# Final RMS norm tail: five output column cuts, and the gain multiply split by row block with the second block's part moved into the closing loop

A Trainium2 kernel in raw Bass, reviewed for correctness before it was run.

## The reference

~~~python
import jax, jax.numpy as jnp
from jax import lax
import numpy as np
D_MODEL = 2048
BATCH = 1
SEQ = 256
DEPTH = 1
CHUNK = 64
HEAD_DIM = 64
N_HEADS_SWA = 16
N_KV_SWA = 4
N_HEADS_FOX = 16
WINDOW = 128
WINDOW_CHUNKS = WINDOW // CHUNK
Q_BLOCK = 128
ROPE_THETA = 10000.0
D_FF = 5632
CONV_W = 3
EPS = 1e-5
NEG_INF = -1e30
MIX_WIDTH = (N_HEADS_SWA + N_HEADS_FOX) * HEAD_DIM
SWA_Q = N_HEADS_SWA * HEAD_DIM
SWA_KV = N_KV_SWA * HEAD_DIM
FOX_W = N_HEADS_FOX * HEAD_DIM
IN_SPLITS = (SWA_Q, SWA_KV, SWA_KV, FOX_W, FOX_W, FOX_W, N_HEADS_FOX)
IN_WIDTH = SWA_Q + 2 * SWA_KV + 3 * FOX_W + N_HEADS_FOX
kernel_name = "hymba_swa_sink_fox_convffn"
def rms_norm(x, g):
    xf = x.astype(jnp.float32)
    y = xf * lax.rsqrt(jnp.mean(xf * xf, axis=-1, keepdims=True) + EPS)
    return (y * g.astype(jnp.float32)).astype(x.dtype)
def rope(x, pos):
    half = HEAD_DIM // 2
    inv_freq = 1.0 / (ROPE_THETA ** (jnp.arange(half, dtype=jnp.float32) * (2.0 / HEAD_DIM)))
    ang = pos.astype(jnp.float32)[:, None] * inv_freq[None, :]
    cos = jnp.cos(ang)[None, :, None, :]
    sin = jnp.sin(ang)[None, :, None, :]
    xf = x.astype(jnp.float32)
    x1, x2 = xf[..., :half], xf[..., half:]
    out = jnp.concatenate([x1 * cos - x2 * sin, x2 * cos + x1 * sin], axis=-1)
    return out.astype(x.dtype)
def swa_sink_attention(q, k, v, sinks):
    B, S = q.shape[0], q.shape[1]
    NC = S // CHUNK
    G = N_HEADS_SWA // N_KV_SWA
    qc = q.reshape(B, NC, CHUNK, N_KV_SWA, G, HEAD_DIM)
    kc = k.reshape(B, NC, CHUNK, N_KV_SWA, HEAD_DIM)
    vc = v.reshape(B, NC, CHUNK, N_KV_SWA, HEAD_DIM)
    def shift_chunks(a, j):
        return jnp.pad(a, ((0, 0), (j, 0), (0, 0), (0, 0), (0, 0)))[:, :NC]
    shifts = list(range(WINDOW_CHUNKS - 1, -1, -1))
    kb = jnp.concatenate([shift_chunks(kc, j) for j in shifts], axis=2)
    vb = jnp.concatenate([shift_chunks(vc, j) for j in shifts], axis=2)
    key_shift = jnp.asarray(np.repeat(np.array(shifts), CHUNK))
    valid = jnp.arange(NC)[:, None] >= key_shift[None, :]
    scale = 1.0 / float(np.sqrt(HEAD_DIM))
    s = jnp.einsum('bnqhgd,bnkhd->bnhgqk', qc, kb).astype(jnp.float32) * scale
    s = jnp.where(valid[None, :, None, None, None, :], s, NEG_INF)
    sink = sinks.astype(jnp.float32).reshape(N_KV_SWA, G)[None, None, :, :, None, None]
    m = jnp.maximum(jnp.max(s, axis=-1, keepdims=True), sink)
    p = jnp.exp(s - m)
    denom = jnp.sum(p, axis=-1, keepdims=True) + jnp.exp(sink - m)
    w = (p / denom).astype(v.dtype)
    o = jnp.einsum('bnhgqk,bnkhd->bnqhgd', w, vb)
    return o.reshape(B, S, N_HEADS_SWA * HEAD_DIM)
def forgetting_attention(q, k, v, log_f):
    B, S = q.shape[0], q.shape[1]
    NB = S // Q_BLOCK
    F = jnp.cumsum(log_f, axis=1).transpose(0, 2, 1)
    kt = k.transpose(0, 2, 1, 3)
    vt = v.transpose(0, 2, 1, 3)
    qb = q.reshape(B, NB, Q_BLOCK, N_HEADS_FOX, HEAD_DIM).transpose(1, 0, 3, 2, 4)
    Fq = F.reshape(B, N_HEADS_FOX, NB, Q_BLOCK).transpose(2, 0, 1, 3)
    key_pos = jnp.arange(S)
    scale = 1.0 / float(np.sqrt(HEAD_DIM))
    def block(args):
        qi, Fqi, i = args
        s = jnp.einsum('bhqd,bhkd->bhqk', qi, kt).astype(jnp.float32) * scale
        s = s + Fqi[..., None] - F[:, :, None, :]
        qpos = i * Q_BLOCK + jnp.arange(Q_BLOCK)
        mask = key_pos[None, :] <= qpos[:, None]
        s = jnp.where(mask[None, None], s, NEG_INF)
        p = jax.nn.softmax(s, axis=-1).astype(vt.dtype)
        return jnp.einsum('bhqk,bhkd->bhqd', p, vt)
    out = lax.map(block, (qb, Fq, jnp.arange(NB)))
    return out.transpose(1, 0, 3, 2, 4).reshape(B, S, N_HEADS_FOX * HEAD_DIM)
def conv_gated_ffn(h, w_up, conv_w, conv_b, w_down):
    S = h.shape[1]
    u = h @ w_up
    up = jnp.pad(u, ((0, 0), (CONV_W - 1, 0), (0, 0)))
    c = conv_b + sum(up[:, j:j + S] * conv_w[j] for j in range(CONV_W))
    gate, val = c[..., :D_FF], c[..., D_FF:]
    return (jax.nn.silu(gate) * val) @ w_down
def setup_inputs(seed: int = 0) -> dict:
    key = jax.random.key(seed)
    ks = jax.random.split(key, 14)
    f32 = jnp.float32
    x = jax.random.normal(ks[0], (BATCH, SEQ, D_MODEL), f32)
    norm_mix = 1.0 + 0.02 * jax.random.normal(ks[1], (DEPTH, D_MODEL), f32)
    w_in = jax.random.normal(ks[2], (DEPTH, D_MODEL, IN_WIDTH), f32) * D_MODEL ** -0.5
    sinks = 0.5 * jax.random.normal(ks[3], (DEPTH, N_HEADS_SWA), f32)
    b_f = jax.random.uniform(ks[4], (DEPTH, N_HEADS_FOX), f32, 1.0, 5.0)
    w_o = jax.random.normal(ks[5], (DEPTH, MIX_WIDTH, D_MODEL), f32) * MIX_WIDTH ** -0.5
    norm_ffn = 1.0 + 0.02 * jax.random.normal(ks[6], (DEPTH, D_MODEL), f32)
    w_up = jax.random.normal(ks[7], (DEPTH, D_MODEL, 2 * D_FF), f32) * D_MODEL ** -0.5
    conv_w = jax.random.normal(ks[8], (DEPTH, CONV_W, 2 * D_FF), f32) * CONV_W ** -0.5
    conv_b = 0.01 * jax.random.normal(ks[9], (DEPTH, 2 * D_FF), f32)
    w_down = jax.random.normal(ks[10], (DEPTH, D_FF, D_MODEL), f32) * D_FF ** -0.5
    norm_final = 1.0 + 0.02 * jax.random.normal(ks[11], (D_MODEL,), f32)
    return {"x": x, "norm_mix": norm_mix, "w_in": w_in, "sinks": sinks, "b_f": b_f,
            "w_o": w_o, "norm_ffn": norm_ffn, "w_up": w_up, "conv_w": conv_w,
            "conv_b": conv_b, "w_down": w_down, "norm_final": norm_final}
def reference(x, norm_mix, w_in, sinks, b_f, w_o, norm_ffn, w_up, conv_w, conv_b, w_down, norm_final):
    B, S = x.shape[0], x.shape[1]
    pos = jnp.arange(S)
    split_at = [int(v) for v in np.cumsum(IN_SPLITS)[:-1]]
    for l in range(DEPTH):
        h = rms_norm(x, norm_mix[l])
        proj = h @ w_in[l]
        qa, ka, va, qf, kf, vf, f_logit = jnp.split(proj, split_at, axis=-1)
        qa = rope(qa.reshape(B, S, N_HEADS_SWA, HEAD_DIM), pos)
        ka = rope(ka.reshape(B, S, N_KV_SWA, HEAD_DIM), pos)
        va = va.reshape(B, S, N_KV_SWA, HEAD_DIM)
        out_a = swa_sink_attention(qa, ka, va, sinks[l])
        qf = qf.reshape(B, S, N_HEADS_FOX, HEAD_DIM)
        kf = kf.reshape(B, S, N_HEADS_FOX, HEAD_DIM)
        vf = vf.reshape(B, S, N_HEADS_FOX, HEAD_DIM)
        log_f = jax.nn.log_sigmoid(f_logit.astype(jnp.float32) + b_f[l].astype(jnp.float32))
        out_b = forgetting_attention(qf, kf, vf, log_f)
        mixed = jnp.concatenate([out_a, out_b], axis=-1)
        x = x + mixed @ w_o[l]
        h = rms_norm(x, norm_ffn[l])
        x = x + conv_gated_ffn(h, w_up[l], conv_w[l], conv_b[l], w_down[l])
    return rms_norm(x, norm_final)
_drawn_inputs = setup_inputs
def setup_inputs(seed=0):
    import zlib
    import numpy as np
    out = dict(_drawn_inputs(seed))
    spreads = {}
    factors = {'norm_mix': 5.78, 'sinks': 8.0, 'norm_ffn': 3.85, 'conv_b': 8.0, 'norm_final': 2.909}
    for name, (base, spread) in spreads.items():
        noise = np.random.default_rng([zlib.crc32(name.encode()), seed]).standard_normal(out[name].shape)
        drawn = base * np.exp(spread * noise) if base else spread * noise
        out[name] = __import__('jax').numpy.asarray(drawn.astype(out[name].dtype))
    for name, factor in factors.items():
        out[name] = (out[name] * factor).astype(out[name].dtype)
    return out
~~~

## The kernel before

This version passed the check below.

Parts that the change does not touch are left out, as marked.

~~~python
import numpy as np
import concourse.bass as bass
from concourse import mybir
from contextlib import ExitStack
F32 = mybir.dt.float32
R32 = mybir.dt.float32r
ALU = mybir.AluOpType
ACT = mybir.ActivationFunctionType
AX = mybir.AxisListType
P = 128
D = 2048
S = 256
KB = D // P
MT = S // P
HD = 64
NKV = 4
NH = 16
F = 5632
FB = F // P
EPS = 1e-5
QSCALE = HD ** -0.5
COL_QA, COL_KA, COL_VA = 0, 1024, 1280
COL_QF, COL_KF, COL_VF, COL_F = 1536, 2560, 3584, 4608
RING = 4
WARM = 9
WARM_AGAIN = 6
LEAD = 3
TILE = 1024
VA_COLS = 256 + NH
SLOT = 4 * VA_COLS
QUADS = 4
UP_PAIRS = FB // 4
QUAD_STEPS = 8
UP_DVE_STEPS = 10
GROUPS = D // 512
DOWN_TILES = FB // 2
T_QUAD = 8
QUAD_TILES = 16
VALUE_TILES = tuple(range(12, 16))
T_WO = T_QUAD + QUADS * QUAD_TILES
PAIRS = KB // 2
T_UP = T_WO + GROUPS * PAIRS
UP_TILES = 8
T_DOWN = T_UP + UP_PAIRS * 2 * UP_TILES
OUT_CUTS = (0, 448, 896, 1536, D)
LAST = RING
SUM_KT = tuple(range(4, 14))
PLAIN_KT = tuple(kt for kt in range(DOWN_TILES) if kt not in SUM_KT)
SUMS_AFTER = ((9, 10, 11, 13, 14, 15, 17, 18, 19, 20), (4, 5, 7, 8, 9, 10, 12, 13, 14, 15))
EXTRA = 2
COMBINE = {0: (0,), 1: (1, 2), 2: (3,), 3: (4,)}
A11, A21, A12, A22 = (0, 0), (0, 1), (1, 0), (1, 1)
S2, S4, S3, S1 = range(4)
def down_plan():
    plan = []
    for g in range(2):
        for i, (half, kt) in enumerate((half, kt) for half in range(2) for kt in PLAIN_KT):
            plan.append((g, "plain", half, kt))
            if i in SUMS_AFTER[g]:
                plan += [(g, "sums", part, SUM_KT[SUMS_AFTER[g].index(i)]) for part in range(4)]
    return plan
DOWN = down_plan()
DOWN_END = len(DOWN)
T_END = T_DOWN + DOWN_END
GROUP_END = [max(t for t, d in enumerate(DOWN) if d[0] == g) + 1 for g in range(2)]
SUMS_END = [max(t for t, d in enumerate(DOWN) if d[0] == g and d[1] == "sums") + 1 for g in range(2)]
def sums_index(t):
    return sum(1 for d in DOWN[:t] if d[1] == "sums" and d[2] == 0)
def raw_slot(t):
    return t % RING if t < 4 * RING else (t - 3 * RING) % (RING + EXTRA)
def raw_before(t):
    return [s for s in range(t) if raw_slot(s) == raw_slot(t)]
def slot_loads(t):
    slot = raw_slot(t)
    return (T_DOWN // RING * 16 + (32 if slot % 2 == 0 else 0) if slot < RING else 0) + 16 * (len(raw_before(t)) + 1)
TSUMS = 2 * len(SUM_KT)
TSUM_TURNS = TSUMS // 2
TURN_DMAS = 10
assert TSUMS % 2 == 0
def turn_tile(turn, k):
    first, last = T_WO + 8, T_DOWN - 2
    return first + (turn * TURN_DMAS + k) * (last - first) // (TSUM_TURNS * TURN_DMAS)
WO_ORDER = [(0, 0), (0, 1), (0, 2), (0, 4), (0, 5), (0, 6), (1, 0), (1, 1), (1, 2), (1, 4),
            (1, 5), (0, 3), (0, 7), (1, 6), (1, 3), (1, 7)] + [(n, p) for n in (2, 3) for p in range(PAIRS)]
WO_LAST = [max(s for s, (g, _) in enumerate(WO_ORDER) if g == n) for n in range(GROUPS)]
WO_FIRST = [min(s for s, (g, _) in enumerate(WO_ORDER) if g == n) for n in range(GROUPS)]
BLOCK = 32
SIDE = P // BLOCK
PARTS_A, PARTS_F, PARTS_Y = 16 * SIDE, 2 * 16 * SIDE, 16 * SIDE
WO_TILES = len(WO_ORDER)
MOVES = {0: (0, 5), 1: (5, 9), 2: (9, 13), 3: (13, SIDE * SIDE)}
SUMS_AHEAD = 6
def step_of(j, v, per, c):
    return j * (2 * per) + (v * per + c)
Y_TURNED = 4
Y_OUT = LEAD + RING
NEXT = QUAD_TILES
PE_SCORES = 13
SOFTMAX = 14
DVE_NORM_A = 15
ACT_EXP = {15: 0, NEXT: 1}
DVE_NORM = {NEXT: 0, NEXT + 1: 1}
TURN_A = NEXT
TURN = {NEXT + 1: 0, NEXT + 2: 1}
OUT_A = TURN_A + LEAD + RING
OUT = {s + LEAD + RING: p for s, p in TURN.items()}
PE_VALUES = NEXT + 7
EVACUATE = NEXT + 8
JOIN_VALUES = NEXT
BIAS = 10
PARTED = (0, 2)
# ... lines 112 to 134 left out
def program(nc, x, norm_mix, w_in, sinks, b_f, w_o, norm_ffn, w_up, conv_w, conv_b, w_down, norm_final,
            ident_c, tri_c, mask_b_c, cos_c, sin_c, out):
    ctx = ExitStack()
    with ctx:
        sbuf = Sbuf(nc)
        sb = sbuf.place
        def ps(name, shape):
            return ctx.enter_context(nc.psum_tensor(name, shape, F32))
        def sem(name):
            return ctx.enter_context(nc.semaphore(name))
        raw = sb("raw", [P, RING, SLOT])
        split = sb("split", [P, RING, 2, SLOT], R32)
        hi, lo = split[:, :, 0], split[:, :, 1]
        nat = sb("nat", [P, MT, D])
        act_at = sbuf.cursor
        act_split = sb("act_split", [P, KB, 2, S], R32)
# ... lines 151 to 209 left out
        sbuf.cursor = region_end
        gfin = sb("gfin", [P, D])
        raw_4 = sb("raw_4", [P, TILE])
        assert sbuf.cursor <= top
# ... lines 214 to 240 left out
        d_x = [sem(f"d_x{i}") for i in range(4)]
        d_id, d_nrm, d_cnv, d_cst, d_tab, d_gf, d_out = (sem(n) for n in (
            "d_id", "d_nrm", "d_cnv", "d_cst", "d_tab", "d_gf", "d_out"))
        hi_done, lo_done, mm_done = sem("hi_done"), sem("lo_done"), sem("mm_done")
        hi_part, lo_part = sem("hi_part"), sem("lo_part")
# ... lines 246 to 267 left out
        s_fp, shi_s, slo_s, first_s, comb_s = (sem(n) for n in (
            "s_fp", "shi_s", "slo_s", "first_s", "comb_s"))
        z_s, zsq_s, z_tot, z_root, z_rms, fin_a, fin_d, part_s, last_s = (sem(n) for n in (
            "z_s", "zsq_s", "z_tot", "z_root", "z_rms", "fin_a", "fin_d", "part_s", "last_s"))
        seeded_s = sem("seeded_s")
        t13_dram = nc.dram_tensor("t13_dram", (TSUMS, P, TILE), F32).ap()
        t42_dram = nc.dram_tensor("t42_dram", (TSUMS, P, TILE), F32).ap()
        nft_dram = nc.dram_tensor("nft_dram", (NH, S), F32).ap()
        r2_dram = nc.dram_tensor("r2_dram", (MT, SIDE, BLOCK), F32).ap()
# ... lines 277 to 308 left out
        root3 = small[:, 18:20]
        r3 = small[:, 20:22]
        ss2 = small[:, 28:36].rearrange("p (m g) -> p m g", m=2)
        tot2 = small[:, 36:38]
# ... lines 313 to 321 left out
        def _(sp):
            def load_x(c):
                for m in range(MT):
                    sp.dma_start(nat[:, m, c * 512:(c + 1) * 512],
                                 x[0, m * P:(m + 1) * P, c * 512:(c + 1) * 512]).then_inc(d_x[c], 16)
            def load(t, slot, dst, src):
# ... lines 328 to 373 left out
            def y_out(s):
                if s in WO_LAST:
                    n = WO_LAST.index(s)
                    sp.wait_ge(yturn_s, n + 1)
                    for a in range(SIDE):
                        c0 = n % 2 * 1024 + a * 256
                        sp.dma_start(flat[:, c0:c0 + 256],
                                     prob_t[a * BLOCK:(a + 1) * BLOCK, n % 2 * 1024:(n % 2 + 1) * 1024].rearrange(
                                         "p (b x) -> p b x", b=SIDE)).then_inc(d_y[n % 2], 16)
            def up_loads(j, first):
                for v in range(2):
                    for kt in range(UP_TILES):
                        load(step_of(j, v, UP_TILES, T_UP + kt), kt % RING, wide(raw, kt % RING),
                             wup[kt][:, :, bass.ds(j * 512 + v * F, 512)])
                        if first and v == 0:
                            y_out(WO_TILES + kt - Y_OUT)
            for s, (n, pair) in enumerate(WO_ORDER):
                load(T_WO + s, s % RING, wide(raw, s % RING), wo[pair][:, :, n * 512:(n + 1) * 512])
                attention(s + NEXT, QUADS - 1)
                y_out(s - Y_OUT)
            up_loads(0, True)
            with sp.Fori(1, UP_PAIRS) as j:
                up_loads(j, False)
            for t, (g, kind, part, kt) in enumerate(DOWN):
                if t < RING:
                    sp.wait_ge(lo_done, T_DOWN + t - (RING - 1))
                elif raw_before(t):
                    sp.wait_ge(lo_done, T_DOWN + raw_before(t)[-1] + 1)
                else:
                    sp.wait_ge(glo_s, UP_PAIRS)
                dst = down_raw(t)[:, 0:TILE]
                if kind == "plain" or part == 0:
                    sp.dma_start(dst.rearrange("p (c n) -> p c n", c=2),
                                 wdn[kt][:, :, (2 * g + part) * 512:(2 * g + part + 1) * 512]).then_inc(d_w[raw_slot(t)], 16)
                elif part == 1:
                    sp.dma_start(dst[:, 512:TILE], wdn[kt][:, 1, (2 * g + 1) * 512:(2 * g + 2) * 512]).then_inc(d_w[raw_slot(t)], 16)
                else:
                    j = sums_index(t - part)
                    sp.wait_ge(tsum_s, j + 1)
                    sp.dma_start(dst, (t13_dram, t42_dram)[part - 2][j]).then_inc(d_w[raw_slot(t)], 16)
            for m in range(MT):
                for k in (2, 0, 1, 3):
                    if k == 1 and m == 1:
                        continue
                    if k < 2:
                        sp.wait_ge(fin_a, 2 * m + k + 1)
                    else:
                        sp.wait_ge(fin_d, 2 * m + k - 1)
                    cols = slice(OUT_CUTS[k], OUT_CUTS[k + 1])
                    sp.dma_start(out[0, m * P:(m + 1) * P, cols], nat[:, m, cols]).then_inc(d_out, 16)
            sp.wait_ge(d_out, 128)
        @block.gpsimd
        def _(pool):
            pool.memset(ones[:], 1.0).then_inc(ones_s, 1)
            pool.wait_ge(d_x[1], 32)
            for j in range(3):
                pool.dma_start(rows[0:2 * FB, 1 + j], conv_w[0, j].rearrange("(b p) -> b p", p=P)).then_inc(d_cnv, 16)
            pool.dma_start(rows[0:2 * FB, 4], conv_b.rearrange("a (b p) -> (a b) p", p=P)).then_inc(d_cnv, 16)
            for dst, src in ((nsink[:, 0], sinks[0].partition_broadcast(P)), (nsink[:, 1], sinks[0].partition_broadcast(P)), (bf_b[:], b_f[0].partition_broadcast(P))):
                pool.dma_start(dst, src).then_inc(d_cst, 16)
            for c in range(4):
                pool.wait_ge(d_x[c], 32)
            def weights(j):
                g = j // len(SUM_KT)
                return wdn[SUM_KT[j % len(SUM_KT)]], slice(g * TILE, (g + 1) * TILE), slice(g * TILE + 512, (g + 1) * TILE)
            def one_at_a_time(turn, step, i):
                if 5 * turn + step > 0:
                    pool.wait_ge(t_done[i], 16 * (5 * turn + step))
                pool.wait_ge(mm_done, turn_tile(turn, 2 * step + i))
            def sums_ready(turn):
                for i in range(2):
                    pool.wait_ge(t_done[i], 16 * 5 * (turn + 1))
                    if 2 * turn + i > 0:
                        pool.wait_ge(tsum_s, 2 * turn + i)
                    pool.memset(small[:, 94:95], 0.0).then_inc(tsum_s, 1)
            def weight_sums(turn):
                for i in range(2):
                    j = 2 * turn + i
                    w, both, right = weights(j)
                    one_at_a_time(turn, 0, i)
                    pool.dma_start(t13_dram[j], w[:, 0, both]).then_inc(t_done[i], 16)
                for i in range(2):
                    j = 2 * turn + i
                    w, both, right = weights(j)
                    one_at_a_time(turn, 1, i)
                    pool.dma_start(t42_dram[j], w[:, 1, both]).then_inc(t_done[i], 16)
                for i in range(2):
                    j = 2 * turn + i
                    w, both, right = weights(j)
                    one_at_a_time(turn, 2, i)
                    pool.dma_start(t13_dram[j].rearrange("p (c n) -> p c n", c=2), w[:, :, right],
                                   accum_op=ALU.add).then_inc(t_done[i], 16)
# ... lines 466 to 494 left out
            pool.wait_ge(z_s, 8)
            pool.dma_start(gfin[:], norm_final.partition_broadcast(P)).then_inc(d_gf, 16)
        @block.scalar
        def _(act):
# ... lines 499 to 522 left out
            def square(m):
                for c in range(4):
                    act.wait_ge(d_x[c], 32)
                if m > 0:
                    st.wait()
                st.done(act.activation(flat[:, 0:D], nat[:, m, :], ACT.Square, accum_out=ss1[:, m:m + 1]))
            act.wait_ge(cst_t, 1)
            act.activation(cst[:, 0:2 * KB], pj[:, 3, 0:2 * KB], ACT.Copy).then_inc(cst_c, 1)
# ... lines 531 to 582 left out
            def attention(s, q):
# ... lines 584 to 589 left out
                if s in ACT_EXP:
                    p = ACT_EXP[s]
                    act.wait_ge(negmax_s, q * 2 + (p + 1))
                    for t, (c0, c1) in enumerate(((0, 128), (128, 384))):
                        for h in range(2):
                            pr = prob_f[:, p, h, c0:c1]
                            ins = act.activation(pr, pr, ACT.Exp, bias=stat_f[:, p, 0, 2 * t + h:2 * t + h + 1],
                                                 accum_out=stat_f[:, p, 1, 2 * t + h:2 * t + h + 1])
# ... lines 598 to 654 left out
            def y_squares(n):
                if n > 0:
                    act.wait_ge(ysq_s, MT * n)
                for m in range(MT):
                    act.wait_ge(y_s, 2 * n + m + 1)
                    act.activation(ysq[:, m], nat[:, m, n * 512:(n + 1) * 512], ACT.Square,
                                   accum_out=ss2[:, m, n:n + 1]).then_inc(ysq_s, 1)
            def y_hi_turned(n):
# ... lines 663 to 735 left out
            def squares(n):
                if n > 0:
                    act.wait_ge(zsq_s, n)
                for m in range(MT):
                    act.wait_ge(z_s, 2 * n + (m + 5))
                    ins = act.activation(z_gain[:, m], nat[:, m, n * 512:(n + 1) * 512], ACT.Square,
                                         accum_out=ss3[:, m, n:n + 1])
                ins.then_inc(zsq_s, 1)
# ... lines 744 to 786 left out
            for m in range(MT):
                if m == 0:
                    act.wait_ge(z_s, 2 * 3 + 5)
                else:
                    act.wait_ge(last_s, 2)
                z = (nat[:, 0, 3 * 512:D], p8)[m]
                act.activation(gfin[:, m * 512:(m + 1) * 512], z, ACT.Square, accum_out=ss3[:, m, 3:4]).then_inc(zsq_s, 1)
                act.wait_ge(zsq_s, 4 + m)
                act.activation(root3[:, m:m + 1], ss3[:, m, 3:4], ACT.Sqrt, bias=part3[:, m:m + 1],
                               scale=1.0 / D).then_inc(z_root, 1)
                act.wait_ge(z_rms, m + 4)
                for c0, c1 in zip(OUT_CUTS[0:2], OUT_CUTS[1:3]):
                    act.activation(nat[:, m, c0:c1], nat[:, m, c0:c1], ACT.Copy, scale=r3[:, m:m + 1]).then_inc(fin_a, 1)
            act.wait_ge(fin_a, 4)
            act.dma_start(out[0, P:2 * P, OUT_CUTS[1]:OUT_CUTS[2]], nat[:, 1, OUT_CUTS[1]:OUT_CUTS[2]]).then_inc(d_out, 16)
        @block.vector
        def _(dve):
# ... lines 804 to 822 left out
            def input_lo(c):
                dve.wait_ge(xhi, c + 1)
                dve.scalar_tensor_tensor(act_lo[:, c], x_banks[c][:, 0:S], g1[:, c:c + 1],
                                         act_hi[:, c].bitcast(F32), ALU.mult, ALU.subtract).then_inc(xlo, 1)
            dve.memset(small[:, 92:93], 0.0).then_inc(z_s, 4)
            dve.memset(eps, EPS).then_inc(pad_s, 1)
# ... lines 829 to 844 left out
            dve.wait_ge(d_cst, 48)
            dve.tensor_scalar(nsink[:], nsink[:], -1.0, None, ALU.mult).then_inc(nsink_s, 1)
            split_lo(6, 2)
            for c in range(12, 16):
# ... lines 849 to 854 left out
            for m in range(MT):
                dve.tensor_scalar(diag[:, m], ident[:], r1c[:, m:m + 1], None, ALU.mult).then_inc(diag_done, 1)
            dve.wait_ge(d_tab, 64)
            dve.tensor_copy(tri[:], tri_f[:]).then_inc(tri_s, 1)
# ... lines 859 to 862 left out
            def rope(dst, scale):
                st.done(dve.scalar_tensor_tensor(rope_a[:], rope_a[:], scale,
                                                 cos_r[:].unsqueeze(1).broadcast_to([P, 2, S]), ALU.mult, ALU.mult))
                st.done(dve.tensor_tensor(swap[:], swap[:], sin_r[:].unsqueeze(1).broadcast_to([P, 2, S]), ALU.mult))
                st.wait()
                return dve.tensor_tensor(dst[:], rope_a[:], swap[:], ALU.add)
            split_lo(T_QUAD, 0)
            dve.wait_ge(evac_a, 1)
            for m in range(MT):
                st.done(dve.scalar_tensor_tensor(fg[:, 0, m], pj[:, m, 256:VA_COLS], r1c[:, m:m + 1],
                                                 bf_b[:], ALU.mult, ALU.add))
            st.wait()
            dve.scalar_tensor_tensor(fg[:, 1], fg[:, 0], -1.0, fg[:, 0], ALU.mult, ALU.max).then_inc(f_abs, 1)
            st.done(dve.tensor_scalar(fg[:, 4], fg[:, 0], 0.0, None, ALU.min))
            split_lo(T_QUAD + 1, 1)
            split_lo(T_QUAD + 2, 2)
# ... lines 879 to 886 left out
            dve.wait_ge(r1b_done, 1)
            dve.tensor_tensor(cos_r[:], cos_t[:], r1b[:], ALU.mult).then_inc(trig_s, 1)
            dve.tensor_tensor(sin_r[:], sin_t[:], r1b[:], ALU.mult).then_inc(trig_s, 1)
            dve.wait_ge(trig_s, 2)
            def turn_quarters(part):
# ... lines 892 to 895 left out
            def attention(s, q):
# ... lines 897 to 905 left out
                for p in range(2) if s == SOFTMAX else ():
# ... lines 907 to 909 left out
                    bias = key_bias[:, bass.ds(q * 4, 4), :]
                    for t, (c0, c1) in enumerate(((0, 128), (128, 384))):
                        for h in range(2):
                            i = 2 * p + h
                            ins = dve.scalar_tensor_tensor(prob_f[:, p, h, c0:c1], fox_banks[p][h][:, c0:c1],
                                                           fq[:, t, i:i + 1], bias[:, i, c0:c1], ALU.add, ALU.add)
                    ins.then_inc(read_s, 1)
                    dve.wait_ge(read_s, q * 2 + (p + 1))
                    for t, (c0, c1) in enumerate(((0, 128), (128, 384))):
                        ins = dve.tensor_reduce(stat_f[:, p, 0, 2 * t:2 * t + 2], prob_f[:, p, :, c0:c1], AX.X, ALU.max,
                                                negate=True)
                    ins.then_inc(negmax_s, 1)
                if s == DVE_NORM_A:
# ... lines 923 to 927 left out
                    dve.tensor_tensor(prob_a, prob_a, stat_a[:, 4].unsqueeze(2).broadcast_to([P, 8, P]),
                                      ALU.mult).then_inc(proba_s, 1)
                if s == JOIN_VALUES:
                    dve.wait_ge(evac_a, q + 2)
                    for m in range(MT):
                        ins = dve.scalar_tensor_tensor(vf[:, m], pj[:, 2 + m, 0:S], r1c[:, m:m + 1], vf[:, m], ALU.mult, ALU.add)
                    ins.then_inc(vf_s, 1)
                if s == TURN_A:
                    dve.wait_ge(proba_s, q + 1)
                    turn_quarters(0)
                if s in DVE_NORM:
# ... lines 939 to 941 left out
                    st.wait()
                    for t, (c0, c1) in enumerate(((0, 128), (128, 384))):
                        pr = prob_f[:, p, :, c0:c1]
                        ins = dve.tensor_tensor(pr, pr, stat_f[:, p, 2, 2 * t:2 * t + 2].unsqueeze(2).broadcast_to([P, 2, c1 - c0]),
                                                ALU.mult)
                    ins.then_inc(prob_s, 1)
                if s in TURN:
# ... lines 949 to 957 left out
            def quad(j, attend):
                for s in range(QUAD_TILES):
                    if s in (8, 12):
                        pair, dst, scale = (1, kf, 1.0) if s == 8 else (0, qf, QSCALE)
                        join_halves(pair, dst, j * 3 + (3 if s == 8 else 4))
                        dve.scalar_tensor_tensor(dst[:], dst[:], scale, r1b[:].unsqueeze(1).broadcast_to([P, 2, S]), ALU.mult,
                                                 ALU.mult).then_inc(kq_s, 1)
                    split_lo(j * QUAD_TILES + (T_QUAD + s + LEAD), (s + LEAD) % RING, s + LEAD in VALUE_TILES)
                    if s == 4:
# ... lines 967 to 994 left out
            def make_y(n):
                for m in range(MT):
                    cols = nat[:, m, n * 512:(n + 1) * 512]
                    dve.tensor_tensor(cols, wo_banks[n % 2][m], cols, ALU.add).then_inc(y_s, 1)
            def turn_y(n):
                dve.wait_ge(y_s, 2 * n + 2)
                for m in range(MT):
                    rows = nat[:, m, n * 512:(n + 1) * 512].rearrange("p (k i b) -> p b k i", k=4, b=SIDE)
                    cols = prob_t[:, n % 2 * 1024:(n % 2 + 1) * 1024].rearrange(
                        "p (b k m i) -> p b k m i", b=SIDE, k=4, m=MT)[:, :, :, m]
                    ins = dve.transpose(cols, rows)
                ins.then_inc(yturn_s, 1)
            def y_lo_turned(n):
                for b in range(4):
                    k = 4 * n + b
                    dve.wait_ge(yhi_s, k + 1)
                    dve.scalar_tensor_tensor(act_lo[:, k].rearrange("p (a x) -> p a x", a=SIDE),
                                             y_turned[n % 2][:, b], g2[:, k:k + 1],
                                             act_hi[:, k].rearrange("p (a x) -> p a x", a=SIDE).bitcast(F32),
                                             ALU.mult, ALU.subtract).then_inc(ylo_s, 1)
            for s, (n, pair) in enumerate(WO_ORDER):
                split_lo(T_WO + s + LEAD, (s + LEAD) % RING)
# ... lines 1017 to 1039 left out
            def scale_rows():
                st.wait()
                for pair in range(2):
                    rows = ub[:, 2 * pair:2 * pair + 2, 2:S + 2]
                    dve.tensor_tensor(rows, rows, r2b[:].unsqueeze(1).broadcast_to([P, 2, S]), ALU.mult).then_inc(u_s, 1)
            def conv_rest(j, v, pair):
                for w in range(2 * pair, 2 * pair + 2):
                    dve.wait_ge(c0_s, step_of(j, v, 4, w + 1))
                    st.done(dve.scalar_tensor_tensor(conv_o[:, v, w], ub[:, w, 1:S + 1], tap(1, j * 4 + (w + v * FB)),
                                                     conv_o[:, v, w], ALU.mult, ALU.add))
                st.wait()
                for w in range(2 * pair, 2 * pair + 2):
                    dve.scalar_tensor_tensor(conv_o[:, v, w], ub[:, w, 0:S], tap(0, j * 4 + (w + v * FB)),
                                             conv_o[:, v, w], ALU.mult, ALU.add).then_inc(conv_s, 1)
            def gate(j):
                dve.wait_ge(silu_s, j + 1)
                dve.wait_ge(conv_s, j * 8 + 8)
                dve.tensor_tensor(conv_o[:, 1], conv_o[:, 0], conv_o[:, 1], ALU.mult).then_inc(gated_s, 1)
            def gated_lo(j):
                dve.wait_ge(ghi_s, j + 1)
# ... lines 1060 to 1120 left out
                dve.wait_ge(s_fp, 4 * q + 3)
                dve.tensor_tensor(sums[:, P:2 * P], whole[:, 2 * P:3 * P], sums[:, 0:P], ALU.subtract).then_inc(s_fp, 1)
            def sums_lo(q):
                dve.wait_ge(shi_s, q + 1)
                dve.tensor_tensor(s_lo[:, q], sums[:, 0:384], s_hi[:, q].bitcast(F32), ALU.subtract)
                dve.tensor_tensor(g_lo[:, 2 * SUM_KT[q], P:2 * P], sums[:, 384:512], g_hi[:, 2 * SUM_KT[q], P:2 * P].bitcast(F32),
                                  ALU.subtract).then_inc(slo_s, 1)
            def combine(g, step):
                whole, sums = wholes[g], sums_of[g]
                c11, c21, c12, c22 = [nat[:, m, (2 * g + n) * 512:(2 * g + n + 1) * 512] for n in range(2) for m in range(2)]
                if step == 0:
                    dve.wait_ge(mm_done, T_DOWN + SUMS_END[g])
                    dve.tensor_tensor(c11, p2, c11, ALU.add).then_inc(comb_s, 1)
                    dve.tensor_tensor(c21, p4, c21, ALU.add).then_inc(comb_s, 1)
                    dve.wait_ge(first_s, g + 1)
                    if g == 0:
                        dve.wait_ge(s_fp, 4 * len(SUM_KT))
                    else:
                        dve.wait_ge(comb_s, 8)
                    dve.tensor_tensor(whole[:], p6, sums[:], ALU.subtract).then_inc(comb_s, 1)
                if step == 1:
                    dve.wait_ge(comb_s, 8 * g + 1)
                    dve.tensor_tensor(c11, c11, sums[:], ALU.add).then_inc(z_s, 1)
                    dve.wait_ge(comb_s, 8 * g + 3)
                    dve.wait_ge(z_s, 4 * g + 5)
                    dve.tensor_tensor(sums[:], whole[:], p7, ALU.subtract).then_inc(comb_s, 1)
                if step == 2:
                    dve.tensor_tensor(c12, c12, whole[:], ALU.add).then_inc(comb_s, 1)
                    dve.wait_ge(comb_s, 8 * g + 4)
                    dve.tensor_tensor(c21, c21, sums[:], ALU.subtract).then_inc(z_s, 1)
                if step == 3:
                    dve.wait_ge(comb_s, 8 * g + 4)
                    dve.tensor_tensor(c22, c22, sums[:], ALU.add).then_inc(comb_s, 1)
                    dve.wait_ge(comb_s, 8 * g + 5)
                    dve.tensor_tensor(c12, p5, c12, ALU.add).then_inc(comb_s, 1)
                if step == 4:
                    dve.wait_ge(comb_s, 8 * g + 6)
                    dve.tensor_tensor(c22, p5, c22, ALU.add).then_inc(comb_s, 1)
            def make_z(n, m):
                cols = nat[:, m, n * 512:(n + 1) * 512]
                dve.tensor_tensor(cols, (p3, p8)[m], cols, ALU.add).then_inc(z_s, 1)
            def gain(n):
                dve.wait_ge(zsq_s, n + 1)
                for m in range(MT):
                    ins = dve.tensor_tensor(nat[:, m, n * 512:(n + 1) * 512], nat[:, m, n * 512:(n + 1) * 512],
                                            gfin[:, n * 512:(n + 1) * 512], ALU.mult)
                ins.then_inc(z_rms, 1)
            def move_blocks(first, last):
                for i in range(first, last):
                    a, b = divmod(i, SIDE)
                    rows = up_banks[1][a * BLOCK:(a + 1) * BLOCK].rearrange("p m (w b i) -> p m w b i", w=4, b=SIDE)[:, :, :, b]
                    dve.tensor_copy(moved[b * BLOCK:(b + 1) * BLOCK, :, a % 2, a // 2::2].rearrange("p w m i -> p m w i"), rows).then_inc(moved_d, 1)
            half = SIDE * SIDE // 2
            dve.wait_ge(mm_done, T_DOWN)
            for t in range(DOWN_END):
                if t == 2:
                    dve.wait_ge(moved_d, half)
                if t == 2:
                    turn_moved(UP_PAIRS - 1, 1)
                if t > 0 and t + SUMS_AHEAD < GROUP_END[0] and DOWN[t + SUMS_AHEAD][:3] == (0, "sums", 0):
                    add_values(sums_index(t + SUMS_AHEAD))
                if t > 0 and t + SUMS_AHEAD - 1 < GROUP_END[0] and DOWN[t + SUMS_AHEAD - 1][:3] == (0, "sums", 0):
                    sums_lo(sums_index(t + SUMS_AHEAD - 1))
                if t + LEAD < DOWN_END:
                    down_lo(t + LEAD)
                if t < 2:
                    move_blocks(half + t * half // 2, half + (t + 1) * half // 2)
                if t == 2:
                    scale_rows()
                if t in (4, 5):
                    conv_rest(UP_PAIRS - 1, 1, t - 4)
                if t == 6:
                    gate(UP_PAIRS - 1)
                if t == 7:
                    gated_lo(UP_PAIRS - 1)
                for g in range(2):
                    for step in COMBINE.get(t - SUMS_END[g], ()):
                        combine(g, step)
                if t == GROUP_END[0]:
                    dve.wait_ge(mm_done, T_DOWN + GROUP_END[0])
                    dve.wait_ge(comb_s, 8)
                    for m in range(MT):
                        make_z(1, m)
                if t == DOWN_END - LAST:
                    dve.wait_ge(mm_done, T_END - LAST)
                    dve.wait_ge(comb_s, 16)
                    dve.tensor_tensor(p8, p8, nat[:, 1, 3 * 512:D], ALU.add).then_inc(seeded_s, 1)
                if t == SUMS_END[1] + 4:
                    dve.wait_ge(d_gf, 16)
                    gain(0)
                if t == SUMS_END[1] + 5:
                    gain(1)
                if t == SUMS_END[1] + 6:
                    gain(2)
                if t == SUMS_END[1] + 7:
                    dve.tensor_reduce(small[:, 26:28], ss3[:, :, 0:3], AX.X, ALU.add).then_inc(z_tot, 1)
                    dve.wait_ge(z_tot, 1)
                    dve.tensor_scalar(part3, small[:, 26:28], 1.0 / D, EPS, ALU.mult, ALU.add).then_inc(part_s, 1)
            dve.wait_ge(comb_s, 16)
            c0, c1 = OUT_CUTS[2:4]
            for m in range(MT):
                if m == 0:
                    dve.wait_ge(last_s, 1)
                    make_z(3, 0)
                    dve.wait_ge(z_s, 2 * 3 + 5)
                    st.done(dve.tensor_tensor(z_gain[:, 0], nat[:, 0, 3 * 512:D], gfin[:, 3 * 512:D], ALU.mult))
                dve.wait_ge(z_root, m + 1)
                dve.reciprocal(r3[:, m:m + 1], root3[:, m:m + 1]).then_inc(z_rms, 1)
                dve.wait_ge(z_rms, m + 4)
                dve.tensor_scalar(nat[:, m, c0:c1], nat[:, m, c0:c1], r3[:, m:m + 1], None, ALU.mult).then_inc(fin_d, 1)
                dve.wait_ge(zsq_s, 4 + m)
                if m == 0:
                    st.wait()
                    dve.tensor_scalar(nat[:, 0, c1:D], z_gain[:, 0], r3[:, 0:1], None, ALU.mult).then_inc(fin_d, 1)
                else:
                    dve.scalar_tensor_tensor(nat[:, 1, c1:D], p8, r3[:, 1:2], gfin[:, c1:D], ALU.mult, ALU.mult).then_inc(fin_d, 1)
        @block.tensor
        def _(pe):
            pe.wait_ge(ones_s, 1)
            def warm(count):
                for n in range(count):
                    pe.matmul(pj[:, 2, 0:P], ones[:], ones[:], start=True, stop=True)
            warm(WARM)
            pe.wait_ge(d_id, 16)
            def turn_x_pair(pr):
                pe.wait_ge(d_x[pr // 2], 32)
                for c in (2 * pr, 2 * pr + 1):
                    if c >= 4:
                        pe.wait_ge(xlo, c - 3)
                    for m in range(MT):
                        ins = pe.transpose(x_banks[c][:, m * P:(m + 1) * P], nat[:, m, c * P:(c + 1) * P], ident[:])
                ins.then_inc(x_t, 1)
            for pr in range(2):
                turn_x_pair(pr)
                if pr == 0:
                    pe.wait_ge(d_nrm, 32)
                    pe.transpose(pj[:, 3, 0:2 * KB], rows[0:2 * KB, 0, :], ident[0:2 * KB, 0:2 * KB]).then_inc(cst_t, 1)
            warm(WARM_AGAIN)
            def mm3(dst, a_hi, a_lo, b_hi, b_lo, start=False):
                pe.matmul(dst, a_hi, b_hi, start=start, stop=False, skip_group_check=True)
                pe.matmul(dst, a_hi, b_lo, start=False, stop=False, skip_group_check=True)
                return pe.matmul(dst, a_lo, b_hi, start=False, stop=True, skip_group_check=True)
            def hi2(dst, a_hi, a_lo, b_hi, start=False):
                pe.matmul(dst, a_hi, b_hi, start=start, stop=False, skip_group_check=True)
                pe.matmul(dst, a_lo, b_hi, start=False, stop=False, skip_group_check=True)
            def lo1(dst, a_hi, b_lo):
                return pe.matmul(dst, a_hi, b_lo, start=False, stop=True, skip_group_check=True)
            def features(t, slot, pair, kt, first):
                wh, wl = narrow(hi, slot), narrow(lo, slot)
                pe.wait_ge(hi_done, t + 1)
                for c in range(4):
# ... lines 1272 to 1386 left out
            def quad(j, attend):
                for s in range(QUAD_TILES):
# ... lines 1389 to 1413 left out
                    elif s == 1:
                        pe.wait_ge(nlf_s, 2)
                        pe.wait_ge(tri_s, 1)
                        for n, c0, c1 in ((0, 0, S), (1, P, S)):
                            ins = pe.matmul(sc_ps[0:NH, 1, c0:c1], fg[:, 5, n], tri_f[:, 0:c1 - c0], start=n == 0,
                                            stop=n == 1, skip_group_check=True)
                        ins.then_inc(nft_ps, 1)
# ... lines 1421 to 1580 left out
def constants():
    pos = np.arange(S)
    inv = (1.0 / (np.float32(10000.0) ** (np.arange(HD // 2, dtype=np.float32) * np.float32(2.0 / HD)))).astype(np.float32)
    ang = (pos.astype(np.float32)[None, :] * inv[:, None]).astype(np.float32)
    cos, sin = np.cos(ang).astype(np.float32), np.sin(ang).astype(np.float32)
    tri = np.triu(np.ones((P, P), np.float32))
    q, k = np.arange(P)[:, None], np.arange(S)[None, :]
    def mask(valid):
        both = np.concatenate([valid(q, k[:, :P]), valid(q + P, k)], axis=1)
# ... lines 1590 to 1597 left out
NAMES = ("x", "norm_mix", "w_in", "sinks", "b_f", "w_o", "norm_ffn", "w_up", "conv_w", "conv_b", "w_down", "norm_final")
def kernel(**inputs):
# ... lines 1600 to 1604 left out
    args = [nc.dram_tensor(name, a.shape, mybir.dt.from_np(a.dtype), kind="ExternalInput").ap()
            for name, a in arrays.items()]
    result = nc.dram_tensor("result", (1, S, D), F32, kind="ExternalOutput").ap()
# ... lines 1608 to 1610 left out
~~~

## The change

The change rebalances the end of the kernel, where the last RMS norm is scaled and written out. The output columns are cut into five pieces instead of four, so that the vector engine finishes two smaller pieces and their stores can start earlier. The gain multiply is split per row block: row block 0 keeps its place beside the last matmuls, and row block 1 is multiplied in the closing loop, while the vector engine would otherwise wait for the second root. The waits on `fin_d` and `d_out` are renumbered to match.

~~~diff
--- before.py
+++ after.py
@@ -41,9 +41,9 @@
 PAIRS = KB // 2
 T_UP = T_WO + GROUPS * PAIRS
 UP_TILES = 8
 T_DOWN = T_UP + UP_PAIRS * 2 * UP_TILES
-OUT_CUTS = (0, 448, 896, 1536, D)
+OUT_CUTS = (0, 256, 768, 1024, 1536, D)
 LAST = RING
 SUM_KT = tuple(range(4, 14))
 PLAIN_KT = tuple(kt for kt in range(DOWN_TILES) if kt not in SUM_KT)
 SUMS_AFTER = ((9, 10, 11, 13, 14, 15, 17, 18, 19, 20), (4, 5, 7, 8, 9, 10, 12, 13, 14, 15))
@@ -411,18 +411,18 @@
                     j = sums_index(t - part)
                     sp.wait_ge(tsum_s, j + 1)
                     sp.dma_start(dst, (t13_dram, t42_dram)[part - 2][j]).then_inc(d_w[raw_slot(t)], 16)
             for m in range(MT):
-                for k in (2, 0, 1, 3):
+                for k in (2, 0, 3, 1, 4):
                     if k == 1 and m == 1:
                         continue
                     if k < 2:
                         sp.wait_ge(fin_a, 2 * m + k + 1)
                     else:
-                        sp.wait_ge(fin_d, 2 * m + k - 1)
+                        sp.wait_ge(fin_d, 3 * m + k - 1)
                     cols = slice(OUT_CUTS[k], OUT_CUTS[k + 1])
                     sp.dma_start(out[0, m * P:(m + 1) * P, cols], nat[:, m, cols]).then_inc(d_out, 16)
-            sp.wait_ge(d_out, 128)
+            sp.wait_ge(d_out, 160)
         @block.gpsimd
         def _(pool):
             pool.memset(ones[:], 1.0).then_inc(ones_s, 1)
             pool.wait_ge(d_x[1], 32)
@@ -1158,14 +1158,12 @@
                     dve.tensor_tensor(c22, p5, c22, ALU.add).then_inc(comb_s, 1)
             def make_z(n, m):
                 cols = nat[:, m, n * 512:(n + 1) * 512]
                 dve.tensor_tensor(cols, (p3, p8)[m], cols, ALU.add).then_inc(z_s, 1)
-            def gain(n):
+            def gain(n, m):
                 dve.wait_ge(zsq_s, n + 1)
-                for m in range(MT):
-                    ins = dve.tensor_tensor(nat[:, m, n * 512:(n + 1) * 512], nat[:, m, n * 512:(n + 1) * 512],
-                                            gfin[:, n * 512:(n + 1) * 512], ALU.mult)
-                ins.then_inc(z_rms, 1)
+                return dve.tensor_tensor(nat[:, m, n * 512:(n + 1) * 512], nat[:, m, n * 512:(n + 1) * 512],
+                                         gfin[:, n * 512:(n + 1) * 512], ALU.mult)
             def move_blocks(first, last):
                 for i in range(first, last):
                     a, b = divmod(i, SIDE)
                     rows = up_banks[1][a * BLOCK:(a + 1) * BLOCK].rearrange("p m (w b i) -> p m w b i", w=4, b=SIDE)[:, :, :, b]
@@ -1206,29 +1204,32 @@
                     dve.wait_ge(comb_s, 16)
                     dve.tensor_tensor(p8, p8, nat[:, 1, 3 * 512:D], ALU.add).then_inc(seeded_s, 1)
                 if t == SUMS_END[1] + 4:
                     dve.wait_ge(d_gf, 16)
-                    gain(0)
+                    gain(0, 0).then_inc(z_rms, 1)
                 if t == SUMS_END[1] + 5:
-                    gain(1)
+                    gain(1, 0).then_inc(z_rms, 1)
                 if t == SUMS_END[1] + 6:
-                    gain(2)
+                    gain(2, 0).then_inc(z_rms, 1)
                 if t == SUMS_END[1] + 7:
                     dve.tensor_reduce(small[:, 26:28], ss3[:, :, 0:3], AX.X, ALU.add).then_inc(z_tot, 1)
                     dve.wait_ge(z_tot, 1)
                     dve.tensor_scalar(part3, small[:, 26:28], 1.0 / D, EPS, ALU.mult, ALU.add).then_inc(part_s, 1)
             dve.wait_ge(comb_s, 16)
-            c0, c1 = OUT_CUTS[2:4]
             for m in range(MT):
                 if m == 0:
                     dve.wait_ge(last_s, 1)
                     make_z(3, 0)
                     dve.wait_ge(z_s, 2 * 3 + 5)
                     st.done(dve.tensor_tensor(z_gain[:, 0], nat[:, 0, 3 * 512:D], gfin[:, 3 * 512:D], ALU.mult))
+                else:
+                    for n in range(3):
+                        gain(n, 1)
                 dve.wait_ge(z_root, m + 1)
                 dve.reciprocal(r3[:, m:m + 1], root3[:, m:m + 1]).then_inc(z_rms, 1)
                 dve.wait_ge(z_rms, m + 4)
-                dve.tensor_scalar(nat[:, m, c0:c1], nat[:, m, c0:c1], r3[:, m:m + 1], None, ALU.mult).then_inc(fin_d, 1)
+                for c0, c1 in zip(OUT_CUTS[2:4], OUT_CUTS[3:5]):
+                    dve.tensor_scalar(nat[:, m, c0:c1], nat[:, m, c0:c1], r3[:, m:m + 1], None, ALU.mult).then_inc(fin_d, 1)
                 dve.wait_ge(zsq_s, 4 + m)
                 if m == 0:
                     st.wait()
                     dve.tensor_scalar(nat[:, 0, c1:D], z_gain[:, 0], r3[:, 0:1], None, ALU.mult).then_inc(fin_d, 1)
~~~

## The check

The check is the build for the chip, then a run in the instruction-level simulator with its race detector on. The run must end, and the outputs must be finite and agree with the reference within bounds. The ways it can end:

A. it passes
B. a data race: two accesses to the same memory (SBUF, PSUM or DRAM) that nothing orders, a PSUM bank conflict among them
C. a semaphore race: a wait that different increments can meet, or an increment or clear that is not ordered with a wait and can change what the wait sees
D. deadlock or hang: instructions wait on each other for ever, whether the build finds the cycle, the simulator stops, or the run times out
E. NaN or inf turns up in an output or on the way
F. wrong values: finite, but they differ from the reference by more than the check allows
G. a read of memory that was never written or still holds another tile's data, or an access out of bounds
H. the build refuses the kernel: no space, an operand or instruction that the hardware rules do not allow, or a check of the builder such as low-precision accumulation
I. the chip stops the program with an error

## The review, before the run

**`gfin`, the place of least trust.** The DMA on the pool queue fills `gfin`, and the vector engine reads it in `gain`. In its closing loop the scalar engine also uses it as a scratch output, in code the change leaves alone: `act.activation(gfin[:, m * 512:(m + 1) * 512], z, ACT.Square, accum_out=ss3[:, m, 3:4])`. Trip m=0 overwrites columns 0:512 and trip m=1 overwrites 512:1024.

Before the change this was sound. `gain(0)` to `gain(2)` read both row blocks at t = `SUMS_END[1]` + 4 to + 6, on the vector engine ahead of `make_z(3, 0)`. That `make_z` raises `z_s` to 11, and the scalar engine waits for it with `act.wait_ge(z_s, 2 * 3 + 5)`. Every read of `gfin[:, 0:1536]` therefore preceded the scratch writes.

After the change, `gain(n, 1)` runs in the m=1 trip of the closing loop:

- `gain(0, 1)` reads `gfin[:, 0:512]`. The m=0 trip has already passed `dve.wait_ge(z_root, 1)` and `dve.wait_ge(zsq_s, 4)`, and both follow the scalar engine's m=0 square. The read is ordered after the overwrite, so it multiplies by squares of z, not by the gain. Row block 1, columns 0:512, is certainly wrong.
- `gain(1, 1)` reads `gfin[:, 512:1024]`. The scalar engine's m=1 square writes the same bytes behind `act.wait_ge(last_s, 2)`, having last heard from the vector engine through `z_rms` ≥ 4, which precedes this read. In the other direction, the vector engine has seen only `zsq_s` ≥ 4 and `z_root` ≥ 1, while the m=1 square raises `zsq_s` to 5. Its `z_root` ≥ 2 wait comes after the gains. `last_s` reports that the last matmuls are done, and nothing shown makes them wait for the late gain. No edge joins the read and the write in either direction.
- `gain(2, 1)` reads columns 1024:1536, which no scratch write touches.

The unordered pair meets the race detector during the run, before any output is compared. If it slipped through, the values would still be wrong.

**`z_rms`.** The three `gain(n, 0)` give 1 to 3, and the reciprocals give 4 and 5. Both engines wait for `m + 4`. The m=1 gains carry no increment, but they precede the reciprocal that gives 5. The vector engine retires in order, and the old `gain` likewise signalled only on its last instruction. `nat[:, 1]` is therefore safe for its scalers.

**`zsq_s`.** `gain(n, 1)` needs at most 3, which is already reached. The in-place write to `nat[:, 1]` follows the square that reads it.

**`fin_a`.** There are two increments per m, over (0,256) and (256,768). The wait `2 * m + k + 1` fits.

**`fin_d`.** There are now three increments per m. The wait `3 * m + k - 1` gives 1, 2, 3 and then 4, 5, 6 for k = 2, 3, 4. This is correct.

**`d_out`.** Row block 0 makes five stores on the sync queue. Row block 1 makes four there and one on the scalar queue, for k = 1. Ten times 16 is 160, which matches.

**Shapes.** The zip over `OUT_CUTS[2:4]` and `OUT_CUTS[3:5]` gives (768,1024) and (1024,1536). It leaves `c1` at 1536, so `c1:D` is 512 wide, as `z_gain[:, 0]` and `p8` require. All 2048 columns are covered once.

**`z_gain[:, 0]`.** It is written after `gain(2, 0)` has waited for `zsq_s` ≥ 3, so the scalar engine's earlier scratch use is over.

**Deadlock.** No new wait asks for a count that is not produced, and no cycle appears. No allocation or operand form is new.

Chances: A 2%, B 84%, C 1%, D 1%, E 1%, F 10%, G 1%, H 0%, I 0%.

Forecast: B.

## The result

The version failed with a data race.

~~~text
RaceCondition: Single-core race (core 0)
WRITE(gfin_98) without proper synchronization with prior op READ(gfin_98) which is DVE instruction #1021, but this WRITE is only synchronized with DVE instructions through #1016.
Prior Instruction I-4174 : DVE TensorTensor wait:S[zsq_s]>=2 out=[dt.float32@nat_51_set+2560:[[4096, 128], [1, 512]]] in=[dt.float32@nat_51_set+2560:[[4096, 128], [1, 512]], dt.float32@gfin_98_set+512:[[2048, 128], [1, 512]]] op=AluOpType.mult 
Current Instruction I-2746 : ACT Activation wait:S[last_s]>=2 out=[dt.float32@gfin_98_set+512:[[2048, 128], [1, 512]], dt.float32@small_57_set+15:[[96, 128], [1, 1]]] in=[dt.float32@pj_set+1536:[[2048, 128], [1, 512]], 0, 1, 0] func=ActivationFunctionType.Square  update:S[zsq_s]++1
~~~

## The repair

A later version passed the same check. Against the failing version:

~~~diff
--- before.py
+++ after.py
@@ -784,19 +784,19 @@
                 if t == SUMS_END[1] + 3:
                     squares(2)
             act.wait_ge(part_s, 1)
             for m in range(MT):
                 if m == 0:
                     act.wait_ge(z_s, 2 * 3 + 5)
                 else:
                     act.wait_ge(last_s, 2)
                 z = (nat[:, 0, 3 * 512:D], p8)[m]
-                act.activation(gfin[:, m * 512:(m + 1) * 512], z, ACT.Square, accum_out=ss3[:, m, 3:4]).then_inc(zsq_s, 1)
+                act.activation(z_gain[:, 1], z, ACT.Square, accum_out=ss3[:, m, 3:4]).then_inc(zsq_s, 1)
                 act.wait_ge(zsq_s, 4 + m)
                 act.activation(root3[:, m:m + 1], ss3[:, m, 3:4], ACT.Sqrt, bias=part3[:, m:m + 1],
                                scale=1.0 / D).then_inc(z_root, 1)
                 act.wait_ge(z_rms, m + 4)
                 for c0, c1 in zip(OUT_CUTS[0:2], OUT_CUTS[1:3]):
                     act.activation(nat[:, m, c0:c1], nat[:, m, c0:c1], ACT.Copy, scale=r3[:, m:m + 1]).then_inc(fin_a, 1)
             act.wait_ge(fin_a, 4)
             act.dma_start(out[0, P:2 * P, OUT_CUTS[1]:OUT_CUTS[2]], nat[:, 1, OUT_CUTS[1]:OUT_CUTS[2]]).then_inc(d_out, 16)
         @block.vector
~~~

## Why

**The fault.** `gfin` has two uses in the closing code: the gain row for the vector engine, and a scratch output for the scalar engine's last squares, `act.activation(gfin[:, m * 512:(m + 1) * 512], z, ACT.Square, accum_out=ss3[:, m, 3:4])`. Only `accum_out` matters there; the elementwise result is thrown away.

In the passing version, all `gain` calls came before `make_z(3, 0)` in the vector engine's program. `make_z` raises `z_s` to the 11 that `act.wait_ge(z_s, 2 * 3 + 5)` asks for, so the gains were over before any scratch write. The change moved `gain(n, 1)` into the m=1 trip, behind that signal. The scalar engine's line was left as it was.

**How the message arises.** The read is `in=[..., gfin_98_set+512 ...]` with `wait:S[zsq_s]>=2`, on `nat` at 2560 = 2048 + 512. That is `gain(1, 1)`. The write has `wait:S[last_s]>=2`, input `pj_set+1536` and output `gfin_98_set+512`, which is the m=1 square.

The scalar engine last heard from the vector engine through `act.wait_ge(z_rms, m + 4)` with m=0, which the m=0 reciprocal satisfies. After that reciprocal the vector engine issues two `tensor_scalar` pieces, the `z_gain` piece, `gain(0, 1)` and `gain(1, 1)`. `gain(1, 1)` is fifth. If waits take no number of their own, the reciprocal is #1016 and the read is #1021, as the tool states.

The tool calls the read the prior operation. So in this run the write is the one that lacked an order.

**A second harm, not reported.** `gain(0, 1)` reads columns 0:512, which the m=0 square has already overwritten. `dve.wait_ge(z_root, 1)` and `dve.wait_ge(zsq_s, 4)` order that read after the write. It is no race, but row block 1 is multiplied by squares of z instead of the gain. The run stopped at the race, so no output with these values was compared.

**The repair.** It changes one line: the square now writes `z_gain[:, 1]`. The closing square was the only write to `gfin` after its load in the lines printed, so both the race and the silent overwrite go. This is a cure; no wait was added to satisfy the checker.

The new scratch is safe by the printed code, though the lines that place `z_gain` are left out. The vector engine's closing code uses only `z_gain[:, 0]`. The scalar engine's own earlier write in `squares(2)` lies behind `part_s`: the vector engine raises it after `gain(2, 0)` has waited for `zsq_s` ≥ 3. The m=1 write follows `act.wait_ge(zsq_s, 4 + m)` of the m=0 trip.

`OUT_CUTS`, the renumbered `fin_d` waits, the 160 on `d_out` and the split `gain` remain as they were, and the repaired version passes. The cuts and the renumbered counts have no part in the fault; the split `gain` is what moved the read, and it passes once the square writes elsewhere.

**Not settled.** No run shows the output of the failing version, nor which of the pair at columns 512:1024 would come first outside this simulation. The lines that raise `last_s` are left out. The message shows only that they carry no order past #1016.

## On a chip

Yes: by the code, `gain(0, 1)` reads overwritten bytes whatever the timing, so row block 1 comes out wrong in columns 0:512. For columns 512:1024 the result would depend on which engine gets there first. The Trainium skill's "Trainium Architecture — The Big Picture" says that the engines run in parallel and that unsynchronised access to the same memory is a real hazard; no chip run is shown.

## The review in hindsight

The forecast was right, and the cause was named down to the pair in the message: `gain(1, 1)` against the m=1 square on `gfin[:, 512:1024]`.

The deciding step was to look at an unchanged line on another engine and ask what had ordered it until then. The review found that `make_z(3, 0)` raising `z_s` to 11 had kept every gain ahead of the scratch writes, and that the moved gains fell behind it. It then counted both directions: the scalar engine knew the vector engine no further than `z_rms` ≥ 4, and the vector engine knew the scalar engine no further than `zsq_s` ≥ 4 and `z_root` ≥ 1. The tool's "only synchronized with DVE instructions through #1016" agrees with the first of these counts.

It also separated the ordered overwrite (columns 0:512, wrong values) from the unordered one (512:1024, a race), and reasoned that the detector would meet the race before any output was compared. That is why B ranked above F. The checks of `fin_d`, `d_out`, `z_rms` and the cuts are borne out, since the repaired version keeps all of them and passes.

## What to carry to other kernels

When a read is moved later in one engine's program, list every later writer of its operands on the other engines, unchanged lines included. A buffer that serves as scratch after its "last" use is a likely victim, because the old order may have hung on a semaphore that the moved read has now passed. Check both kinds of harm: a read with no order against the write is a race, while a read ordered after the overwrite raises no race and takes the wrong data. Giving the scratch output another place removed both here; the new place needs the same check against its own readers and writers.
